# A change to a kernel

A Trainium2 kernel in raw Bass for eight cores. Each change is traced through the code before it is run; then its result is given, and at the end why.

## The inputs

From the reference program:

~~~python
D_MODEL = 1024
BATCH = 8
SEQ = 2048
DEPTH = 2
MEM_LEN = 256
XA_HEADS = 4
XA_HEAD_DIM = D_MODEL // XA_HEADS
D_FF = 2816
FOURIER_WIDTH = D_MODEL // 2
FOURIER_GROUPS = 4
FOURIER_GC = FOURIER_WIDTH // FOURIER_GROUPS
CONV_WIDTH = D_MODEL // 2
CONV_GROUPS = 4
CONV_GC = CONV_WIDTH // CONV_GROUPS
CONFORMER_K = 31
EVEN_IN = FOURIER_WIDTH + 2 * CONV_WIDTH
EVEN_MIX = FOURIER_WIDTH + CONV_WIDTH
SHORT_WIDTH = D_MODEL
SHORT_K = 3
N_EVEN = (DEPTH + 1) // 2
N_ODD = DEPTH // 2
N_NORMS = 8
EPS = 1e-6
HALF = 0.5
kernel_name = "hybrid_fourier_conformer_shortconv_encoder"
def setup_inputs(seed: int = 0) -> dict:
    key = jax.random.key(seed)
    ks = jax.random.split(key, 24)
    f32 = jnp.float32
    def nrm(k, shape, fan_in):
        return jax.random.normal(k, shape, f32) * (fan_in ** -0.5)
    def gain(k, shape):
        return 1.0 + 0.05 * jax.random.normal(k, shape, f32)
    def bias(k, shape):
        return 0.02 * jax.random.normal(k, shape, f32)
    return {
        "x": jax.random.normal(ks[0], (BATCH, SEQ, D_MODEL), f32),
        "mem": jax.random.normal(ks[1], (BATCH, MEM_LEN, D_MODEL), f32),
        "norm_g": gain(ks[2], (DEPTH, N_NORMS, D_MODEL)),
        "mem_norm_g": gain(ks[3], (DEPTH, D_MODEL)),
        "ffn_w_gate": nrm(ks[4], (DEPTH, 2, D_MODEL, D_FF), D_MODEL),
        "ffn_w_up": nrm(ks[5], (DEPTH, 2, D_MODEL, D_FF), D_MODEL),
        "ffn_w_down": nrm(ks[6], (DEPTH, 2, D_FF, D_MODEL), D_FF),
        "xa_wq": nrm(ks[7], (DEPTH, D_MODEL, D_MODEL), D_MODEL),
        "xa_wkv": nrm(ks[8], (DEPTH, D_MODEL, 2 * D_MODEL), D_MODEL),
        "xa_wo": nrm(ks[9], (DEPTH, D_MODEL, D_MODEL), D_MODEL),
        "ev_w_in": nrm(ks[10], (N_EVEN, D_MODEL, EVEN_IN), D_MODEL),
        "ev_fourier_w": nrm(ks[11], (N_EVEN, FOURIER_GROUPS, FOURIER_GC, FOURIER_GC), FOURIER_GC),
        "ev_dw_w": nrm(ks[12], (N_EVEN, CONFORMER_K, CONV_WIDTH), CONFORMER_K),
        "ev_dw_b": bias(ks[13], (N_EVEN, CONV_WIDTH)),
        "ev_gn_g": gain(ks[14], (N_EVEN, CONV_WIDTH)),
        "ev_gn_b": bias(ks[15], (N_EVEN, CONV_WIDTH)),
        "ev_w_out": nrm(ks[16], (N_EVEN, EVEN_MIX, D_MODEL), EVEN_MIX),
        "od_w_in": nrm(ks[17], (N_ODD, D_MODEL, 3 * SHORT_WIDTH), D_MODEL),
        "od_conv_w": nrm(ks[18], (N_ODD, SHORT_K, SHORT_WIDTH), SHORT_K),
        "od_w_out": nrm(ks[19], (N_ODD, SHORT_WIDTH, D_MODEL), SHORT_WIDTH),
    }
~~~

## The kernel

This version passes the check below. Parts that the changes do not touch are left out, as marked.

~~~python
import numpy as np
import concourse.bass as bass
import concourse.mybir as mybir
from concourse.bass_utils import run_bass_kernel_spmd
F32 = mybir.dt.float32
BF16 = mybir.dt.bfloat16
AF = mybir.ActivationFunctionType
ALU = mybir.AluOpType
AX = mybir.AxisListType
D = 1024
S = 2048
DFF = 2816
# ... lines 13 to 15 left out
TB = 512
# ... lines 17 to 66 left out
def panel_specs():
# ... lines 68 to 70 left out
    for l in range(L):
        for f in range(2):
            for j in range(NJ):
                for nm, gu in (("ffn_w_gate", "g"), ("ffn_w_up", "u")):
                    specs.append((("gu", l, f, j, gu), 1024,
# ... lines 76 to 142 left out
        self.before = before.at if before else {}
    def tick(self, *key):
        self.n += 1
        self.at[key] = self.n
        return 1
# ... lines 148 to 161 left out
class Ring:
# ... lines 163 to 166 left out
        self.before = before.at if before else {}
# ... lines 168 to 175 left out
    def take(self, w, key, sem=None, last=None):
        while self.nxt in self.held:
            self.nxt = (self.nxt + 1) % self.n
        i = self.nxt
        self.nxt = (i + 1) % self.n
        self.free(w, i)
        self.until[i] = (sem, last) if sem is not None else None
        self.at[key] = i
        return i
    def take_pair(self, w, key, sem, last):
        while True:
            p = (self.nxt + 1) // 2 % (self.n // 2)
            self.nxt = (2 * p + 2) % self.n
            if 2 * p not in self.held and 2 * p + 1 not in self.held:
                break
        for i in (2 * p, 2 * p + 1):
            self.free(w, i)
            self.until[i] = (sem, last)
        self.at[key] = p
        return p
    def take_pair_at(self, w, p, key, sem, last):
        for i in (2 * p, 2 * p + 1):
            self.free(w, i)
            self.until[i] = (sem, last)
        self.at[key] = p
        return p
KV_FROM = (0, 2, 6, 10, 16)
def panel_order():
    order = []
    for l in range(L):
        for hf in range(2):
            for j in range(NJ):
                order += [(("gu", l, 0, j, "g"), hf), (("gu", l, 0, j, "u"), hf)]
# ... lines 209 to 226 left out
        for hf in range(2):
            for j in range(NJ):
                order += [(("gu", l, 1, j, "g"), hf), (("gu", l, 1, j, "u"), hf)]
    return order
def build(before=None):
# ... lines 232 to 248 left out
    TS = [sb("ts%d" % i, OFF_X + i * 3072, [3, TB], BF16) for i in range(3)]
# ... lines 250 to 252 left out
    KP1 = [sb("kp1_%d" % i, OFF_X + 21504 + i * 2048, [TB], F32) for i in range(2)]
    KP5 = [sb("kp5_%d" % i, OFF_X + 25600 + i * 2048, [TB], F32) for i in range(2)]
    KU2 = [sb("ku2_%d" % i, OFF_X + 29696 + i * 2048, [TB], F32) for i in range(2)]
    KU3 = [sb("ku3_%d" % i, OFF_X + 33792 + i * 2048, [TB], F32) for i in range(2)]
# ... lines 257 to 259 left out
    SS = [sb("s%d" % i, OFF_S + i * 2048, [TB], F32) for i in range(2)]
# ... lines 261 to 269 left out
    PP = [nc.alloc_psum_tensor("pp%d" % i, [128, 2 * TB], F32) for i in range(4)]
    P = [PP[b // 2][:, (b % 2) * TB:(b % 2 + 1) * TB] for b in range(8)]
# ... lines 272 to 280 left out
    FE = ar("FE", 49152, [4, 4, TB], BF16)
# ... lines 282 to 284 left out
    AB = ar("AB", 98304, [4, 4, TB], BF16)
# ... lines 286 to 292 left out
    FB = [ar("FB%d" % i, 16384 + i * 4096, [4, TB], BF16) for i in range(2)]
# ... lines 294 to 321 left out
    mm = sem("mm")
# ... lines 323 to 328 left out
    gate = sem("gate")
# ... lines 330 to 336 left out
    ca = sem("copy_act")
    cd = sem("copy_dve")
# ... lines 339 to 374 left out
    bank = ring("bank", 8)
# ... lines 376 to 385 left out
    def tbs(tb):
        return slice(tb * TB, (tb + 1) * TB)
    def kk_(kk):
        return slice(kk * 128, (kk + 1) * 128)
    def panel(w, key, tag=0):
        n = where[key, tag]
        w.wait_ge(wsl[n % NSLOT], 16 * (n // NSLOT + 1))
        return SLOTS[n % NSLOT]
# ... lines 394 to 396 left out
    def feed(e, w, upto):
        while fed[0] < min(upto, len(order)):
            n = fed[0]
            if n >= NSLOT:
# ... lines 401 to 405 left out
                if was[0] == "gu":
# ... lines 407 to 448 left out
    def xn_ready(w, u, t0, t1):
        for t in range(t0, t1):
            if u == 0 and t < 8:
                by = cd if head_by_dve(t) else ca
                w.wait_ge(by, by["ht", t])
            elif turned_by_dve(u, t):
                w.wait_ge(xt[t % 4], xt[t % 4]["x", u, t])
            else:
                w.wait_ge(ca, ca["xt", u, t])
    def head_by_dve(t):
        return t in (0, 2)
    def square_sum(e, w, src, col, scale, key):
        s = sring.take(w, ("sq",) + key, sq, key)
# ... lines 462 to 492 left out
    def dve_pre(e, w, u, t):
# ... lines 494 to 499 left out
        i = xring.take(w, ("x", u, t))
        if u == 0 and t < 8:
            xring.until[i] = (mm, ("turn", t))
# ... lines 503 to 531 left out
    def tile_turn_pe(e, w, u, t, fixed):
# ... lines 533 to 535 left out
        if fixed:
            p = bank.take_pair_at(w, TURNS, ("xt", u, t), ca, ("xt", u, t))
        else:
            p = bank.take_pair(w, ("xt", u, t), ca, ("xt", u, t))
# ... lines 540 to 584 left out
            w.wait_ge(xnt, xnt["x", u, NT - 1 if u > 0 else 7])
            sp_gain(e, 1, subs[u + 1][1] * 8 + subs[u + 1][3], gt1, "pre", u + 1)
    def tail_act(e, w, u, n, last):
        if n == 1:
            act_sq_pre(e, w, u, last)
    def tail_pool(e, w, u, n, last):
        if n == 1:
            pool_pre(e, w, u, last)
    def tail_dve(e, w, u, n, last):
        if n == 1:
            dve_pre(e, w, u, last - 1)
        if n == 3:
            dve_pre(e, w, u, last)
    def tail_sp(e, w, u, last):
        sp_turn(e, w, u, last - 1)
        sp_turn(e, w, u, last)
    def chain_act(e, w, u, t, t0, half):
        act_sq_post(e, w, u, t, half)
        if u + 1 < NU and t > t0 and not held_post(u, t):
            act_sq_pre(e, w, u + 1, t - 1)
    def chain_pool(e, w, u, t, t0, half):
        pool_post(e, w, u, t, half)
        if u + 1 < NU and t > t0 and not held_post(u, t):
            pool_pre(e, w, u + 1, t - 1)
    def chain_dve(e, w, u, t, t0):
        if u + 1 < NU and t > t0 + 1:
            dve_pre(e, w, u + 1, t - 2)
        if not held_post(u, t):
            dve_post(e, w, u, t)
    def chain_sp(e, w, u, t, t0):
        if u + 1 < NU and t > t0 + 1:
            sp_turn(e, w, u + 1, t - 2)
        if subs[u][0] == "ffn":
            sp_store(e, w, u, t)
            if t + 4 < NT:
                sp_load(e, w, u, t + 4)
    def lo(hf):
        return slice(32 * hf, 32 * hf + 16)
    def hi(hf):
        return slice(32 * hf + 16, 32 * hf + 32)
    def tg(t):
        return slice(4 * t, 4 * t + 4)
    def part(groups, k0):
        return [XN[:, groups, k0 + k, :] for k in range(4)]
    def sums(sa):
        return [sa[:, :, k, :] for k in range(4)]
    def after_att(u, hf):
        return hf == 0 and u > 0 and subs[u - 1][0] == "att"
    def held_post(u, t):
        return subs[u][0] == "ffn" and (t == 7 or t == NT - 1 and u + 1 < NU and subs[u + 1][0] == "ffn")
    def late_tile(u, hf):
        if hf:
            return (u, 7)
        return (u - 1, NT - 1) if u > 0 else None
    def late_pre(u, hf):
        if after_att(u, hf):
            return range(11, NT)
        if hf:
            return range(6, 8) if u + 1 < NU else range(0)
        return range(NT - 2, NT) if u > 0 else range(0)
    def key_no(u, hf, j):
        return NJ * (2 * ffns.index(u) + hf) + j
    def half_sums_dve(e, w, u, hf):
        if u > 0 and hf == 0 and subs[u - 1][0] == "att":
            for t in range(2, 6):
                w.wait_ge(xs[t], xs[t][u - 1, t])
        xn_ready(w, u, 8 * hf, 8 * hf + 8)
        a11, a12 = XN[:, lo(hf), 0:4, :], XN[:, lo(hf), 4:8, :]
        a21, a22 = XN[:, hi(hf), 0:4, :], XN[:, hi(hf), 4:8, :]
        if hf == 1:
            w.wait_ge(mm, mm["p7", u, 0, NJ - 1])
        elif u > 0 and subs[u - 1][0] == "ffn":
            w.wait_ge(mm, mm["p7", u - 1, 1, NJ - 1])
        e.tensor_tensor(out=SA1[:, :, :, :], in0=a21, in1=a22, op=ALU.add).then_inc(ssum.h, ssum.tick(u, hf, 1))
        w.wait_ge(ssum, ssum[u, hf, 1])
        e.tensor_tensor(out=SA2[:, :, :, :], in0=SA1[:, :, :, :], in1=a11, op=ALU.subtract).then_inc(ssum.h, ssum.tick(u, hf, 2))
        e.tensor_tensor(out=a21, in0=a11, in1=a21, op=ALU.subtract).then_inc(ssum.h, ssum.tick(u, hf, 3))
        w.wait_ge(ssum, ssum[u, hf, 2])
        e.tensor_tensor(out=SA4[:, :, :, :], in0=a12, in1=SA2[:, :, :, :], op=ALU.subtract).then_inc(ssum.h, ssum.tick(u, hf, 4))
    def turn_pe(e, w, t):
        i = xring["x", 0, t]
        w.wait_ge(idl, 16)
        w.wait_ge(xnt, xnt["x", 0, t])
        p = bank.take_pair(w, ("turn", t), cd if head_by_dve(t) else ca, ("ht", t))
        for kk in range(8):
            ins = e.matmul(PP[p][:, kk_(kk)], lhsT=XNT[i][:, kk_(kk)], rhs=IDM[:, :], start=True, stop=True)
        ins.then_inc(mm.h, mm.tick("turn", t))
    def turned(p):
        return PP[p][:, :].rearrange("p (k a r) -> p k a r", k=8, a=4)
    def turn_act(e, w, t):
        w.wait_ge(mm, mm["turn", t])
        e.activation(out=xn_tile(t), in_=turned(bank["turn", t]), func=AF.Copy).then_inc(ca.h, ca.tick("ht", t))
    def turn_dve(e, w, t):
        w.wait_ge(mm, mm["turn", t])
        e.tensor_copy(out=xn_tile(t), in_=turned(bank["turn", t])).then_inc(cd.h, cd.tick("ht", t))
    def tile_sums_dve(e, w, t):
        def key(n):
            return (0, 0, n) if t == 7 else (0, 0, n, t)
        xn_ready(w, 0, t - 4, t - 3)
        xn_ready(w, 0, t, t + 1)
        a11, a12 = XN[:, tg(t - 4), 0:4, :], XN[:, tg(t - 4), 4:8, :]
        a21, a22 = XN[:, tg(t), 0:4, :], XN[:, tg(t), 4:8, :]
        s1, s2, s4 = SA1[:, tg(t - 4), :, :], SA2[:, tg(t - 4), :, :], SA4[:, tg(t - 4), :, :]
        e.tensor_tensor(out=s1, in0=a21, in1=a22, op=ALU.add).then_inc(ssum.h, ssum.tick(*key(1)))
        w.wait_ge(ssum, ssum[key(1)])
        e.tensor_tensor(out=s2, in0=s1, in1=a11, op=ALU.subtract).then_inc(ssum.h, ssum.tick(*key(2)))
        e.tensor_tensor(out=a21, in0=a11, in1=a21, op=ALU.subtract).then_inc(ssum.h, ssum.tick(*key(3)))
        w.wait_ge(ssum, ssum[key(2)])
        e.tensor_tensor(out=s4, in0=a12, in1=s2, op=ALU.subtract).then_inc(ssum.h, ssum.tick(*key(4)))
    def head_tiles(u, t):
        return (6 + 2 * t, 7 + 2 * t) if u == 0 and 1 <= t <= 4 else ()
    def ring_free(w, u, hf, j):
        n = key_no(u, hf, j)
        if n >= 3:
            v, h, jp = ffns[(n - 3) // (2 * NJ)], (n - 3) // NJ % 2, (n - 3) % NJ
            w.wait_ge(mm, mm["p4", v, h, jp])
        if hf == 0 and j < 3 and u > 0 and subs[u - 1][0] == "att":
            w.wait_ge(xs[j], xs[j][u - 1, j])
            w.wait_ge(xnt, xnt["x", u, 2])
    def col_sums_dve(e, w, u, hf, j):
        l, f = subs[u][1], subs[u][2]
        g, up = panel(w, ("gu", l, f, j, "g"), hf), panel(w, ("gu", l, f, j, "u"), hf)
        ts = TS[key_no(u, hf, j) % 3]
        ring_free(w, u, hf, j)
        e.tensor_tensor(out=ts[:, 2, :], in0=up[:, TB:2 * TB], in1=up[:, 0:TB], op=ALU.subtract).then_inc(tsum_a.h, tsum_a.tick(u, hf, j, 3))
        w.wait_ge(tsum_a, tsum_a[u, hf, j, 3])
        e.tensor_tensor(out=ts[:, 1, :], in0=ts[:, 2, :], in1=g[:, 0:TB], op=ALU.add).then_inc(tsum_a.h, tsum_a.tick(u, hf, j, 2))
        e.tensor_tensor(out=up[:, 0:TB], in0=up[:, 0:TB], in1=g[:, 0:TB], op=ALU.subtract).then_inc(tsum_b.h, tsum_b.tick(u, hf, j, 1))
        w.wait_ge(tsum_a, tsum_a[u, hf, j, 2])
        e.tensor_tensor(out=ts[:, 0, :], in0=g[:, TB:2 * TB], in1=ts[:, 1, :], op=ALU.subtract).then_inc(tsum_b.h, tsum_b.tick(u, hf, j, 4))
    def quarter(e, b, wt, mov, start):
        for k in range(4):
            ins = e.matmul(P[b], lhsT=wt[:, kk_(k)], rhs=mov[k], start=start and k == 0, stop=k == 3, skip_group_check=not start)
        return ins
    def p4_pe(e, w, u, hf, j):
        w.wait_ge(tsum_b, tsum_b[u, hf, j, 4])
        w.wait_ge(keep, keep["u3", u, hf, j])
# ... lines 722 to 741 stand in the diff
                quarter(e, b, ts[:, 1, :], sums(SA2), False).then_inc(mm.h, mm.tick("p6", u, hf, j))
                w.wait_ge(ssum, ssum[u, hf, 4])
                w.wait_ge(keep, keep["p5", u, hf, j])
                quarter(e, c, up[:, TB:2 * TB], sums(SA4), False).then_inc(mm.h, mm.tick("p3", u, hf, j))
                give(("gu", l, f, j, "g"), hf, "p3", u, hf, j)
                give(("gu", l, f, j, "u"), hf, "p3", u, hf, j)
                if j:
                    p4_pe(e, w, u, hf, j - 1)
                w.wait_ge(keep, keep["u2", u, hf, j])
                quarter(e, b, ts[:, 2, :], part(hi(hf), 0), False).then_inc(mm.h, mm.tick("p7", u, hf, j))
            for t in range(8 * hf, 8 * hf + 8):
                p = bank.take_pair(w, ("out", u, t), xres, (u, t))
                for nb in range(2):
                    for j in range(NJ):
                        w.wait_ge(prod, prod[u, j, t // 4])
                        w.wait_ge(wd[j], wd[j][u])
                        ins = e.matmul(P[2 * p + nb], lhsT=H[:, j, tr(t % 8)], rhs=WD[:, j, tbs(nb)], start=j == 0, stop=j == NJ - 1)
                    ins.then_inc(mm.h, mm.tick("out", u, t, nb))
                    if t == 8 * hf and nb == 0:
                        p4_pe(e, w, u, hf, NJ - 1)
                for h in head_tiles(u, t - 1):
                    tile_turn_pe(e, w, 0, h, False)
    def keep_act(e, w, name, dst, b, u, hf, j):
        w.wait_ge(mm, mm[{"p1": "p1", "p5": "p5", "u2": "p6", "u3": "p7"}[name], u, hf, j])
        e.activation(out=dst[:, :], in_=P[b], func=AF.Copy).then_inc(keep.h, keep.tick(name, u, hf, j))
    def silu_act(e, w, u, hf, j, second):
        tb = 2 * hf + second
        if second:
            w.wait_ge(mm, mm["p4", u, hf, j])
        else:
            w.wait_ge(comb, comb["c11", u, hf, j])
        s = sring.take(w, ("g", u, j, tb), prod, (u, j, tb))
        e.activation(out=SS[s][:, :], in_=P[bank["b" if second else "a", u, hf, j]], func=AF.Silu).then_inc(gate.h, gate.tick(u, j, tb))
    def ffn_act(e, w, u):
        if u > 0 and subs[u - 1][0] == "att":
            for t in range(5, 10):
                w.wait_ge(xs[t], xs[t][u - 1, t])
        for hf in range(2):
            for j in range(NJ):
                if j == 0 and after_att(u, hf):
                    act_sq_post(e, w, u - 1, NT - 1, False)
                    w.wait_ge(xnt, xnt["x", u, 9])
                if j in (1, 3) and late_pre(u, hf):
                    act_sq_pre(e, w, u + hf, late_pre(u, hf)[-2 if j == 1 else -1])
                if j >= 2:
                    w.wait_ge(comb, comb["c11", u, hf, j - 2])
                    w.wait_ge(comb, comb["c22", u, hf, j - 2])
                    w.wait_ge(comb, comb["c12", u, hf, j - 2])
                if u == 0 and hf == 1 and j == 0:
                    w.wait_ge(xnt, xnt["x", 0, NT - 1])
                b, c = bank["b", u, hf, j], bank["c", u, hf, j]
                keep_act(e, w, "p1", KP1[j % 2], b, u, hf, j)
                keep_act(e, w, "p5", KP5[j % 2], c, u, hf, j)
                keep_act(e, w, "u2", KU2[j % 2], b, u, hf, j)
                silu_act(e, w, u, hf, j, 0)
                if j:
                    silu_act(e, w, u, hf, j - 1, 1)
                if j >= 2:
                    w.wait_ge(prod, prod[u, j - 2, 2 * hf + 1])
                keep_act(e, w, "u3", KU3[j % 2], b, u, hf, j)
            silu_act(e, w, u, hf, NJ - 1, 1)
            for t in range(8 * hf, 8 * hf + 8):
                chain_act(e, w, u, t, 8 * hf, True)
                for h in head_tiles(u, t - 1):
                    tile_turn_act(e, w, 0, h)
                for h in head_tiles(u, t):
                    act_sq_pre(e, w, 0, h)
    def down_rows(j):
        return range(j - 1 + (j >= 9) + (j >= 15), j + (j >= 8) + (j >= 14)) if j < NJ - 1 else ()
    def ffn_pool(e, w, u, l, f):
        for hf in range(2):
            for j in range(NJ):
                if j == 0 and after_att(u, hf):
                    pool_post(e, w, u - 1, NT - 1, False)
                if hf == 0 and j:
                    if u > 0:
                        w.wait_ge(mm, mm["out", u - 1, NT - 1, 1])
                    for c in down_rows(j):
                        rows(e, ("row", "ffn_w_down", (l, f), c), WD[:, c, :], wd[c], (u,))
                freed(e, w, 2)
# ... lines 822 to 831 left out
    def h1_dve(e, w, u, hf, j):
        tb = 2 * hf + 1
        w.wait_ge(gate, gate[u, j, tb])
# ... lines 835 to 837 left out
    def ffn_dve(e, w, u):
        for hf in range(2):
            for j in range(NJ):
# ... lines 841 to 845 left out
                w.wait_ge(mm, mm["p2", u, hf, j])
                w.wait_ge(keep, keep["p1", u, hf, j])
# ... lines 848 to 855 left out
                w.wait_ge(gate, gate[u, j, 2 * hf])
# ... lines 857 to 883 left out
        for hf in range(2):
# ... lines 885 to 918 left out
    def norm_dve(e, w, l, mt):
        w.wait_ge(rstd, rstd["m", l, mt])
        w.wait_ge(mg, mg[l])
        i = xring.take(w, ("m", l, mt))
# ... lines 923 to 925 left out
    def norm_pe(e, w, l, mt):
        i = xring["m", l, mt]
        w.wait_ge(xnt, xnt["m", l, mt])
        p = bank.take_pair(w, ("mt", l, mt), ca, ("mt", l, mt))
# ... lines 930 to 936 left out
    def kv_pe(e, w, l, c):
        wt = panel(w, ("lin", "xa_wkv", l, c))
        for mt in range(2):
            w.wait_ge(ca, ca["mt", l, mt])
        b = bank.take(w, ("kv", l, c), ca, ("kv", l, c))
# ... lines 942 to 947 left out
    def scores_pe(e, w, l, h, part_):
        wt = [panel(w, ("wqt", l, 2 * h + dc)) for dc in range(2)]
        w.wait_ge(ca, ca["kv", l, 2 * h + 1])
        p = bank.take_pair_at(w, TURNS, ("aw", l, h, part_), ca, ("aw", l, h, part_))
# ... lines 952 to 965 left out
    def values_pe(e, w, l, h, mt):
        wt = [panel(w, ("row", "xa_wo", l, 2 * h + dc)) for dc in range(2)]
        w.wait_ge(ca, ca["kv", l, 8 + 2 * h + 1])
        p = bank.take_pair_at(w, TURNS, ("vw", l, h, mt), ca, ("vw", l, h, mt))
# ... lines 970 to 1009 left out
    def glu_pe(e, w, u, k, tb):
        wg = panel(w, ("lin", "ev_w_in", 0, 8 + k))
        wv = panel(w, ("lin", "ev_w_in", 0, 4 + k))
        xn_ready(w, u, 4 * tb, 4 * tb + 4)
        b = bank.take(w, ("g", u, k, tb), gate, (u, k, tb))
        group(e, P[b], [(wg[:, kk_(kk)], XN[:, 16 * tb:16 * tb + 16, kk, :]) for kk in range(8)]).then_inc(mm.h, mm.tick("g", u, k, tb))
        b = bank.take(w, ("u", u, k, tb), prod, (u, k, tb))
# ... lines 1017 to 1020 left out
    def glu_act(e, w, u, k, tb):
        w.wait_ge(mm, mm["g", u, k, tb])
        s = sring.take(w, ("g", u, k, tb), prod, (u, k, tb))
        e.activation(out=SS[s][:, :], in_=P[bank["g", u, k, tb]], func=AF.Sigmoid).then_inc(gate.h, gate.tick(u, k, tb))
    def glu_dve(e, w, u, k, tb):
        w.wait_ge(gate, gate[u, k, tb])
# ... lines 1027 to 1030 left out
        e.tensor_tensor(out=CC[:, 16 + tb * TB:16 + (tb + 1) * TB], in0=P[bank["u", u, k, tb]], in1=SS[s][:, :],
# ... lines 1032 to 1039 left out
    def spread_dve(e, w, k, h):
        pnl = panel(w, ("tz", k, h))
# ... lines 1042 to 1048 left out
    def fin_pe(e, w, g, tb):
        wt = panel(w, ("lin", "ev_w_in", 0, g))
        b = bank.take(w, ("uf", g, tb), ca, ("uf", g, tb))
# ... lines 1052 to 1059 left out
    def conv_pe(e, w, i, kb):
        w.wait_ge(blk, blk[i, 1])
        w.wait_ge(spread, spread[i, kb // 2])
        b = bank.take(w, ("cv", i, kb), ca if kb % 2 == 0 else cd, ("cv", i, kb))
# ... lines 1064 to 1074 left out
    def conv_dve(e, w, i, kb):
# ... lines 1076 to 1078 left out
        e.tensor_copy(out=YT[:, kb, :, :].rearrange("p b c -> p c b"), in_=P[bank["cv", i, kb]].rearrange("p (c b) -> p c b", c=8)
                      ).then_inc(cd.h, cd.tick("cv", i, kb))
    def back_dve(e, w, i):
        w.wait_ge(ca, ca["cv", i, 2])
        w.wait_ge(cd, cd["cv", i, 3])
# ... lines 1084 to 1096 left out
    def centre_pe(e, w, i):
        w.wait_ge(ones, ones["mean"])
        w.wait_ge(convb, convb[i])
        for tb in range(4):
            b = bank.take(w, ("mu", i, tb), cen, (i, tb))
# ... lines 1102 to 1111 left out
        for hf in range(2):
# ... lines 1113 to 1115 left out
    def scale_pe(e, w, i):
        for tb in range(4):
            w.wait_ge(cen2, cen2[i, tb // 2])
            b = bank.take(w, ("var", i, tb), lnv, (i, tb))
# ... lines 1120 to 1123 left out
        for hf in range(2):
# ... lines 1125 to 1131 left out
        for hf in range(2):
# ... lines 1133 to 1139 left out
        for hf in range(2):
# ... lines 1141 to 1144 left out
    def fold_dve(e, w, g):
# ... lines 1146 to 1153 left out
        for kind, op in ((0, ALU.add), (2, ALU.subtract)):
            e.tensor_tensor(out=FE[:, kind, g, :], in0=ev[:, 0:TB], in1=ev[:, H1:TB:-1], op=op).then_inc(fold_.h, fold_.tick("f", kind, g))
        e.tensor_copy(out=E5[:, g:g + 1], in_=ev[:, TB:TB + 1]).then_inc(fold_.h, fold_.tick("e5", g))
        w.wait_ge(fold_, fold_["o", g])
        e.tensor_tensor(out=FE[:, 1, g, 1:TB], in0=od[:, 1:TB], in1=od[:, H1 - 1:TB:-1], op=ALU.subtract).then_inc(fold_.h, fold_.tick("f", 1, g))
        e.tensor_tensor(out=FE[:, 3, g, 0:TB - 1], in0=od[:, 1:TB], in1=od[:, H1 - 1:TB:-1], op=ALU.add).then_inc(fold_.h, fold_.tick("f", 3, g))
        e.tensor_copy(out=FE[:, 3, g, TB - 1:TB], in_=od[:, TB:TB + 1]).then_inc(fold_.h, fold_.tick("all", g))
# ... lines 1161 to 1175 left out
    def channel_pe(e, w, g):
# ... lines 1177 to 1179 left out
        for tt in range(4):
            b = bank.take(w, ("ab", tt, g), ca if by_act(tt) else cd, ("ab", tt, g))
# ... lines 1182 to 1184 left out
    def middle_pe(e, w):
        b = bank.take(w, ("ab5",), ca, ("ab5",))
# ... lines 1187 to 1189 left out
        b = bank.take(w, ("fk",), ca, ("fk",))
# ... lines 1191 to 1202 left out
    def channel_dve(e, w, g):
        for tt in (1, 3):
            w.wait_ge(conv1, conv1[3]) if tt == 1 else w.wait_ge(scl, scl[3, 1])
            w.wait_ge(mm, mm["ab", tt, g])
            e.tensor_copy(out=AB[:, tt, g, :], in_=P[bank["ab", tt, g]]).then_inc(cd.h, cd.tick("ab", tt, g))
    def seq_pe(e, w, par):
        acc = []
        for g in range(4):
            acc.append(bank.take(w, ("fb", par, g), ca if by_act(g) else cd, ("fb", par, g)))
            bank.held.add(acc[g])
        for ki in range(2):
            kind = 2 * par + ki
            for ttp in range(2):
                wt = panel(w, ("dft", kind, ttp))
                for g in range(4):
                    for ti in range(2):
                        tt = 2 * ttp + ti
                        w.wait_ge(ca if by_act(tt) else cd, (ca if by_act(tt) else cd)["ab", tt, g])
# ... lines 1221 to 1224 left out
        if par == 0:
            w.wait_ge(ca, ca["ab5"])
            for g in range(4):
                e.matmul(P[acc[g]], lhsT=AB5[0:1, g, :], rhs=CB[0:1, CB_ALT:CB_ALT + TB], start=False, stop=True).then_inc(
# ... lines 1229 to 1240 left out
    def seq_dve(e, w, par):
        for g in (1, 3):
            seq_done(w, par, g)
            e.tensor_copy(out=FB[par][:, g, :], in_=P[bank["fb", par, g]]).then_inc(cd.h, cd.tick("fb", par, g))
    def fourier_pe(e, w, par):
        for g in range(4):
            w.wait_ge(ca if by_act(g) else cd, (ca if by_act(g) else cd)["fb", par, g])
            b = bank.take(w, ("ya", par, g, 0), ca, ("ya", par, g, 0))
            e.matmul(P[b], lhsT=CB[:, CB_FW + g * 128:CB_FW + (g + 1) * 128], rhs=FB[par][:, g, :], start=True, stop=True).then_inc(
                mm.h, mm.tick("ya", par, g, 0))
            b = bank.take(w, ("ya", par, g, 1), cd, ("ya", par, g, 1))
            e.matmul(P[b], lhsT=CB[:, CB_FWR + g * 128:CB_FWR + (g + 1) * 128], rhs=FB[par][:, g, :], start=True, stop=True).then_inc(
                mm.h, mm.tick("ya", par, g, 1))
        if par == 0:
            w.wait_ge(ca, ca["fk"])
            b = bank.take(w, ("yk",), cd, ("yk",))
# ... lines 1257 to 1263 left out
    def fourier_dve(e, w, par):
        for g in range(4):
            w.wait_ge(mm, mm["ya", par, g, 1])
            b = bank["ya", par, g, 1]
            if par == 0:
                ins = e.tensor_copy(out=YA[:, g, H1 + 2:S:2], in_=P[b][:, TB - 1:0:-1])
            else:
                ins = e.tensor_copy(out=YA[:, g, H1 + 1:S:2], in_=P[b][:, TB - 1::-1])
            ins.then_inc(cd.h, cd.tick("ya", par, g, 1))
        if par == 0:
            w.wait_ge(mm, mm["yk"])
            e.tensor_copy(out=YA[:, :, H1], in_=P[bank["yk",]][:, 0:4]).then_inc(cd.h, cd.tick("yk"))
    def even_pe(e, w, u, l):
# ... lines 1277 to 1325 left out
        for t in range(NT):
            p = bank.take_pair(w, ("out", u, t), xres, (u, t))
            for nb in range(2):
                beside_pe(e, w, u, l, t, nb)
                for n, kk in enumerate((4, 5, 6, 7, 0, 1, 2, 3)):
                    if kk < 4:
                        w.wait_ge(ca, ca["ya", 1, kk, 0])
                        w.wait_ge(cd, cd["ya", 1, kk, 1])
# ... lines 1334 to 1513 left out
    def odd_gated_pe(e, w, u, i, hf):
        wb = panel(w, ("lin", "od_w_in", 0, i), hf)
        for tb in (2 * hf, 2 * hf + 1):
            b = bank.take(w, ("b", i, tb), yo, (i, tb))
            group(e, P[b], [(wb[:, kk_(kk)], XN[:, 16 * tb:16 * tb + 16, kk, :]) for kk in range(8)]).then_inc(mm.h, mm.tick("b", i, tb))
        give(("lin", "od_w_in", 0, i), hf, "b", i, 2 * hf + 1)
    def odd_pe(e, w, u, l):
        for hf in range(2):
            for i in range(8):
                wc = panel(w, ("lin", "od_w_in", 0, 8 + i), hf)
                wv = panel(w, ("lin", "od_w_in", 0, 16 + i), hf)
                for tb in (2 * hf, 2 * hf + 1):
                    xn_ready(w, u, 4 * tb, 4 * tb + 4)
# ... lines 1527 to 1532 left out
                    b = bank.take(w, ("g", u, i, tb), gate, (u, i, tb))
                    group(e, P[b], [(wc[:, kk_(kk)], XN[:, 16 * tb:16 * tb + 16, kk, :]) for kk in range(8)]).then_inc(mm.h, mm.tick("g", u, i, tb))
                    b = bank.take(w, ("u", u, i, tb), prod, (u, i, tb))
# ... lines 1536 to 1545 left out
        for t in range(NT):
            p = bank.take_pair(w, ("out", u, t), xres, (u, t))
# ... lines 1548 to 1554 left out
    def odd_act(e, w, u, l):
        for hf in range(2):
            for i in range(8):
# ... lines 1558 to 1565 left out
                for tb in (2 * hf, 2 * hf + 1):
# ... lines 1567 to 1569 left out
                    s = sring.take(w, ("g", u, i, tb), prod, (u, i, tb))
                    e.activation(out=SS[s][:, :], in_=P[bank["g", u, i, tb]], func=AF.Copy).then_inc(gate.h, gate.tick(u, i, tb))
# ... lines 1572 to 1595 left out
    def odd_gated_dve(e, w, u, i, hf):
        tt = TT[i % 2]
        w.wait_ge(tap, tap[i, hf, 2])
        for tb in (2 * hf, 2 * hf + 1):
            w.wait_ge(mm, mm["b", i, tb])
            b = bank["b", i, tb]
            lo = tb * TB
            m = TB
            t0 = lo - (0 if hf == 0 else HS - 1)
            if tb == 1:
                m = TB - 1
                e.tensor_copy(out=BE[:, i:i + 1], in_=P[b][:, TB - 1:TB]).then_inc(yo.h, yo.tick("be", i))
            e.tensor_tensor(out=YO[:, i, lo:lo + m], in0=P[b][:, 0:m], in1=tt[:, t0:t0 + m], op=ALU.mult).then_inc(yo.h, yo.tick(i, tb))
        if hf == 1:
            e.tensor_tensor(out=YO[:, i, HS - 1:HS], in0=BE[:, i:i + 1], in1=tt[:, 0:1], op=ALU.mult).then_inc(yo.h, yo.tick("last", i))
    def odd_dve(e, w, u, l):
        for hf in range(2):
            for i in range(8):
# ... lines 1614 to 1622 left out
                for tb in (2 * hf, 2 * hf + 1):
                    if hf == 0 and i == 0:
                        tail_dve(e, w, u, 1 + 2 * tb, NT - 1)
                    w.wait_ge(gate, gate[u, i, tb])
                    w.wait_ge(mm, mm["u", u, i, tb])
                    s = sring["g", u, i, tb]
                    o = 1 + tb * TB if hf == 0 else 2 + tb * TB - HS
                    e.tensor_tensor(out=cv[:, o:o + TB], in0=P[bank["u", u, i, tb]], in1=SS[s][:, :], op=ALU.mult).then_inc(
# ... lines 1631 to 1644 left out
        for hf in range(2):
# ... lines 1646 to 1678 left out
    def scores_of_pe(e, w, u, l, s):
        p = bank.take_pair(w, ("sc", u, s), pn, (u, s))
        xn_ready(w, u, s, s + 1)
# ... lines 1682 to 1686 left out
    def probs_pe(e, w, u, l, t):
        w.wait_ge(pn, pn[u, t])
        p = bank.take_pair_at(w, TURNS, ("pt", u, t), ca, ("pt", u, t))
# ... lines 1690 to 1698 left out
    def out_pe(e, w, u, l, t):
        p = bank.take_pair(w, ("out", u, t), xres, (u, t))
# ... lines 1701 to 1715 left out
                tile_turn_pe(e, w, u, 13, True)
            if 1 <= s < NT:
                probs_pe(e, w, u, l, s - 1)
            if s >= 2:
                out_pe(e, w, u, l, s - 2)
            if s in (2, 3):
                tile_turn_pe(e, w, u, 12 + s, True)
        bank.held.clear()
    def exps_act(e, w, u, s):
        c = SA + 12 * (s % 4)
        p = bank["sc", u, s]
        w.wait_ge(rowmax, rowmax[u, s])
        for h in range(4):
            sl = PP[p][:, h * MEM:(h + 1) * MEM]
            e.activation(out=sl, in_=sl, func=AF.Exp, bias=st(c + h), accum_out=st(c + 4 + h)).then_inc(expo.h, expo.tick(u, s, h))
    def att_act(e, w, u, l):
        tile_turn_act(e, w, u, 12)
        tail_act(e, w, u, 1, NT - 1)
        tile_turn_act(e, w, u, 13)
        for s in range(NT + 2):
            if s in (3, 4):
                tile_turn_act(e, w, u, 11 + s)
            if 0 <= s - 3:
                act_sq_post(e, w, u, s - 3, False)
            if 0 <= s - 4:
                act_sq_pre(e, w, u + 1, s - 4)
            if s < NT:
                exps_act(e, w, u, s)
            if 0 <= s - 1 < NT:
                probs_act(e, w, u, l, s - 1)
    def maxima_dve(e, w, u, s):
        c = SA + 12 * (s % 4)
        w.wait_ge(mm, mm["sc", u, s, 1])
        e.tensor_reduce(out=st(c, 4), in_=heads(bank["sc", u, s]), axis=AX.X, op=ALU.max, negate=True).then_inc(
            rowmax.h, rowmax.tick(u, s))
    def probs_dve(e, w, u, l, t):
        c = SA + 12 * (t % 4)
        p = bank["sc", u, t]
        w.wait_ge(expo, expo[u, t, 3])
        e.reciprocal(out=st(c + 8, 4), in_=st(c + 4, 4)).then_inc(rsum.h, rsum.tick(u, t))
        w.wait_ge(rsum, rsum[u, t])
        if t >= 2:
            w.wait_ge(mm, mm["pt", u, t - 2])
        rs = st(c + 8, 4).rearrange("p (a b) -> p a b", b=1).to_broadcast([128, 4, MEM])
        e.tensor_tensor(out=PN[l][t % 2][:, :].rearrange("p (h m) -> p h m", h=4), in0=heads(p), in1=rs, op=ALU.mult).then_inc(
            pn.h, pn.tick(u, t))
    def att_dve(e, w, u, l):
        tail_dve(e, w, u, 1, NT - 1)
        for s in range(NT + 2):
            if s == 1:
                tail_dve(e, w, u, 3, NT - 1)
            if 0 <= s - 1 < NT:
                probs_dve(e, w, u, l, s - 1)
            if 0 <= s - 5 < 11:
                dve_pre(e, w, u + 1, s - 5)
            if s == 16:
                half_sums_dve(e, w, u + 1, 0)
            if s < NT:
                maxima_dve(e, w, u, s)
            if s == 17:
                col_sums_dve(e, w, u + 1, 0, 0)
            if 0 <= s - 3:
                dve_post(e, w, u, s - 3)
    def att_pool(e, w, u, l):
        tail_pool(e, w, u, 1, NT - 1)
        for s in range(NT + 2):
            if 0 <= s - 3:
                pool_post(e, w, u, s - 3, False)
            if 0 <= s - 4:
                pool_pre(e, w, u + 1, s - 4)
    def att_sp(e, w, u, l):
        tail_sp(e, w, u, NT - 1)
        sp_tables(e, w, u)
        for t in range(NT):
            if 1 <= t < 12:
                sp_turn(e, w, u + 1, t - 1)
            sp_store(e, w, u, t)
    with nc.Block() as block:
        @block.tensor
        def _(e):
# ... lines 1796 to 1801 stand in the diff
                elif kind == "att":
                    att_pe(e, w, u, l)
                elif l == 0:
                    even_pe(e, w, u, l)
                else:
                    odd_pe(e, w, u, l)
        @block.scalar
        def _(e):
            w = Waits(e)
            sp_gain(e, 1, 0, gt1, "pre", 0)
            for t in range(8):
                act_sq_pre(e, w, 0, t)
                if t == 2:
                    turn_act(e, w, 1)
                if t >= 4:
                    turn_act(e, w, t - 1)
            turn_act(e, w, 7)
            for u, (kind, l, f, _a, _b) in enumerate(subs):
                if kind == "ffn":
                    ffn_act(e, w, u)
                elif kind == "att":
                    att_act(e, w, u, l)
                elif l == 0:
                    even_act(e, w, u, l)
                else:
                    odd_act(e, w, u, l)
        @block.vector
        def _(e):
            w = Waits(e)
            e.memset(ONESC[:, :], 1.0 / 128.0).then_inc(ones.h, ones.tick("mean"))
            e.memset(st(NST - 1), -0.5).then_inc(ones.h, ones.tick("nh"))
            for t in range(8):
                dve_pre(e, w, 0, t)
                if t in (1, 3):
                    turn_dve(e, w, t - 1)
                if t >= 5:
                    tile_sums_dve(e, w, t - 1)
            col_sums_dve(e, w, 0, 0, 0)
            tile_sums_dve(e, w, 7)
            for u, (kind, l, f, _a, _b) in enumerate(subs):
                if kind == "ffn":
                    ffn_dve(e, w, u)
                elif kind == "att":
                    att_dve(e, w, u, l)
                elif l == 0:
                    even_dve(e, w, u, l)
                else:
                    odd_dve(e, w, u, l)
        @block.gpsimd
        def _(e):
            w = Waits(e)
            e.dma_start(out=IDM[:, :], in_=idd).then_inc(idl.h, 16)
# ... lines 1854 to 1860 stand in the diff
                if kind == "ffn":
                    ffn_pool(e, w, u, l, f)
                elif kind == "att":
                    att_pool(e, w, u, l)
                elif l == 0:
                    even_pool(e, w, u, l)
                else:
                    odd_pool(e, w, u, l)
        @block.sync
        def _(e):
            w = Waits(e)
            for t in range(8):
                load_head(e, w, t)
            e.dma_start(out=CF[:, :], in_=cfd).then_inc(cfl.h, 16)
            for u, (kind, l, f, _a, _b) in enumerate(subs):
                if kind == "ffn":
                    ffn_sp(e, w, u)
                elif kind == "att":
                    att_sp(e, w, u, l)
                elif l == 0:
                    even_sp(e, w, u, l)
                else:
                    odd_sp(e, w, u, l)
            for t in range(NT):
                w.wait_ge(yst[t], 16)
    return nc, made
_NC_CACHE = {}
def run(inputs, cores=NCORES, trace=False):
    inp = {k_: np.asarray(v, dtype=np.float32) for k_, v in inputs.items()}
    wflat = pack_weights(inp)
    cf, cb, gt = pack_consts(inp)
    if "nc" not in _NC_CACHE:
        _first, counts = build()
        _NC_CACHE["nc"], _again = build(counts)
    nc = _NC_CACHE["nc"]
    in_maps = []
    for b in range(cores):
        in_maps.append({
            "x": np.ascontiguousarray(inp["x"][b]),
            "mem": np.ascontiguousarray(inp["mem"][b]),
            "wflat": wflat, "cf": cf, "cb": cb, "gt": gt, "idm": np.eye(128, dtype=np.float32),
        })
    res = run_bass_kernel_spmd(nc, in_maps, core_ids=list(range(cores)), trace=trace)
    out = np.stack([np.asarray(res.results[b]["y"]) for b in range(cores)], axis=0)
    return out.astype(np.float32), res
def kernel(**inputs):
    out, _ = run(inputs)
    return out
~~~

## The check

Each version is built for the chip and then run in the instruction-level simulator with its race detector on. The run must end, and the outputs must be finite and agree with the reference within bounds. A version can fail by a data race, a semaphore race, a deadlock, NaN or inf, wrong values, a read of memory that it has not written, or a refusal by the build. The simulator fills memory that was never written with NaN and refuses most reads of bytes that still belong to an earlier tile. The race detector takes semaphore waits and drains, with what follows from them, as order. Queue order serves between TensorE's matmuls and transposes, except in the row-tile case below; on another engine it does not order a compute instruction's write after an earlier compute instruction's read, whatever the distance. It also counts as data races, when nothing orders them, two engines on one PSUM bank and 32-partition quadrant, reads included; two matmuls from different row tiles of one tiling mode into one bank and quadrant; and two Pool instructions in which different Q7 cores both read or both write the same 16 partitions, the cores being counted from each operand's start partition. A wait on an engine's compute instruction covers its earlier compute instructions. Most reads of SBUF or PSUM bytes last written under another tensor's name are refused, padding included.

## Change 1, to the kernel above

~~~diff
--- before.py
+++ after.py
@@ -722,20 +722,33 @@
         ts = TS[key_no(u, hf, j) % 3]
         b = bank["b", u, hf, j]
         quarter(e, b, ts[:, 0, :], part(hi(hf), 4), False).then_inc(mm.h, mm.tick("p4", u, hf, j))
+    def p1_pe(e, w, u, hf, j, g):
+        xn_ready(w, u, 8 * hf, 8 * hf + 4)
+        b = bank.take(w, ("b", u, hf, j), gate, (u, j, 2 * hf + 1))
+        quarter(e, b, g[:, 0:TB], part(lo(hf), 0), True).then_inc(mm.h, mm.tick("p1", u, hf, j))
+    def p2_pe(e, w, u, hf, j, g):
+        a = bank.take(w, ("a", u, hf, j), gate, (u, j, 2 * hf))
+        quarter(e, a, g[:, TB:2 * TB], part(lo(hf), 4), True).then_inc(mm.h, mm.tick("p2", u, hf, j))
+    def head_columns(u, hf):
+        return 2 if u == 0 and hf == 0 else 0
+    def head_column_pe(e, w, j):
+        g = panel(w, ("gu", 0, 0, j, "g"), 0)
+        p1_pe(e, w, 0, 0, j, g)
+        p2_pe(e, w, 0, 0, j, g)
     def ffn_pe(e, w, u, l, f):
         for hf in range(2):
             for j in range(NJ):
                 g, up = panel(w, ("gu", l, f, j, "g"), hf), panel(w, ("gu", l, f, j, "u"), hf)
                 ts = TS[key_no(u, hf, j) % 3]
-                xn_ready(w, u, 8 * hf, 8 * hf + 4)
-                b = bank.take(w, ("b", u, hf, j), gate, (u, j, 2 * hf + 1))
-                quarter(e, b, g[:, 0:TB], part(lo(hf), 0), True).then_inc(mm.h, mm.tick("p1", u, hf, j))
+                if j >= head_columns(u, hf):
+                    p1_pe(e, w, u, hf, j, g)
+                b = bank["b", u, hf, j]
                 c = bank.take(w, ("c", u, hf, j), prod, (u, j, 2 * hf))
                 w.wait_ge(ssum, ssum[u, hf, 1])
                 w.wait_ge(tsum_b, tsum_b[u, hf, j, 1])
                 quarter(e, c, up[:, 0:TB], sums(SA1), True).then_inc(mm.h, mm.tick("p5", u, hf, j))
-                a = bank.take(w, ("a", u, hf, j), gate, (u, j, 2 * hf))
-                quarter(e, a, g[:, TB:2 * TB], part(lo(hf), 4), True).then_inc(mm.h, mm.tick("p2", u, hf, j))
+                if j >= head_columns(u, hf):
+                    p2_pe(e, w, u, hf, j, g)
                 w.wait_ge(ssum, ssum[u, hf, 2])
                 w.wait_ge(tsum_a, tsum_a[u, hf, j, 2])
                 w.wait_ge(keep, keep["p1", u, hf, j])
@@ -1796,6 +1809,8 @@
             w = Waits(e)
             for t in range(8):
                 turn_pe(e, w, t)
+                if t in (5, 6):
+                    head_column_pe(e, w, t - 5)
             for u, (kind, l, f, _a, _b) in enumerate(subs):
                 if kind == "ffn":
                     ffn_pe(e, w, u, l, f)
@@ -1854,7 +1869,7 @@
             feed(e, w, 2)
             for t in range(8):
                 pool_pre(e, w, 0, t)
-                if t == 3:
+                if t == 2:
                     feed(e, w, 4)
             feed(e, w, NSLOT)
             for u, (kind, l, f, _a, _b) in enumerate(subs):
~~~

### Trace

1. The diff, hunk by hunk.
   - New `p1_pe` and `p2_pe` hold the old p1 and p2 code: XN reads, a take of bank "b" or "a", and an mm tick.
   - `head_columns` gives 2 for u=0, hf=0, else 0. `head_column_pe` waits for the panel g of column j, then runs p1 and p2.
   - `ffn_pe` skips p1 and p2 for those two columns, reads `b = bank["b", u, hf, j]`, and still takes "c" itself.
   - The tensor block calls `head_column_pe` for j=0 after turn 5 and for j=1 after turn 6.
   - The Pool block issues `feed(e, w, 4)` at t==2 in place of t==3.

2. Operands of the early p1 and p2. `part(lo(0), 0)` is `XN[:, 0:16, 0..3, :]` and `part(lo(0), 4)` is chunks 4..7; with `tg(t) = 4t..4t+4` these are tiles 0 to 3. `p1_pe` calls `xn_ready(w, 0, 0, 4)`, which waits cd for tiles 0 and 2 and ca for tiles 1 and 3. p2 follows on the same engine with those waits already passed. Does DVE rewrite these tiles while PE reads? `tile_sums_dve` writes `a21`, at `tg(t)` for t=4..7, and the SA buffers; `a11` and `a12` at `tg(t - 4)` are only read. That part closes.

3. Can `xn_ready` at the early place hang? ht 3 is `turn_act(e, w, 3)`, run by ACT at t=4 after mm turn 3, which PE issued before turn 5. ht 0 and ht 2 are `turn_dve` at DVE's t=1 and t=3, ht 1 is ACT at t=2. None needs anything of PE beyond turn 3. No hang here.

4. Panel operands. `panel_order` starts with g0, u0, g1, u1 for hf 0, so `panel(w, ("gu", 0, 0, 0, "g"), 0)` is n=0 and j=1 gives n=2. `feed(e, w, 2)` covers n=0 and 1; `feed(e, w, 4)` at t==2 covers n=2 and 3. `panel` waits `wsl[n % NSLOT]` for 16. Does DVE alter g before p1 reads it? `col_sums_dve` writes `ts` and `up[:, 0:TB]` only; g is an input. The bytes are those the old p1 read. The earlier feed on Pool does not depend on PE for n < NSLOT as far as the printed `if n >= NSLOT` shows. Closed.

5. Bank order before the change. `take_pair` uses `p = (self.nxt + 1) // 2 % (self.n // 2)` with n=8, then `nxt = 2p + 2` mod 8. Eight turns give pairs 0,1,2,3,0,1,2,3 and return to nxt 0 (taking a start of 0). Column 0 then takes b=0, c=1, a=2, column 1 takes b=3, c=4, a=5, and column 2 takes b=6, c=7, a=0. Bank 0 for column 2 waits gate (0, 0, 1), whose p4 was issued within column 1. So a reuse distance of eight banks spans the needed PE work, and the old order runs.

6. Bank order after the change, from nxt 0.
   - Turns 0 to 3: pairs 0,1,2,3, nxt 0. Turn 4: pair 0, nxt 2. Turn 5: pair 1, nxt 4.
   - `head_column_pe(0)`: b takes bank 4, a takes bank 5, nxt 6. Their earlier owner is turn 2, freed by cd ht 2.
   - Turn 6: `(6 + 1) // 2 = 3`, banks 6 and 7, nxt 0; freed by ht 3.
   - `head_column_pe(1)`: b takes bank 0, a takes bank 1, nxt 2; freed by ca ht 4, ACT at t=5.
   - Turn 7: `(2 + 1) // 2 = 1`, banks 2 and 3, nxt 4; freed by ca ht 5.

   All of these owners can finish, so PE gets through the head.

7. First trip of `ffn_pe`, u=0, hf=0, j=0. `j >= head_columns(u, hf)` is 0 >= 2, so p1 is skipped; `b = bank["b", 0, 0, 0]` is 4. Then `c = bank.take(w, ("c", u, hf, j), prod, (u, j, 2 * hf))` runs with nxt 4. The question is whether bank 4 is skipped because it is in use. `take` passes over a bank only `while self.nxt in self.held`; the new functions never add to `held`, and no printed line of the head does. So c takes bank 4, the bank that holds p1 of this same column.

8. What `self.free(w, 4)` waits for. The body of `free` is left out, but `take` stores `self.until[i] = (sem, last)`, and `p1_pe` stored `gate, (u, j, 2 * hf + 1)`, that is (gate, (0, 0, 1)). The use of `before` supplies counts for ticks that later blocks make. That gate tick comes from `silu_act(e, w, u, hf, j - 1, 1)`, run by ACT in its column 1, after `w.wait_ge(mm, mm["p4", u, hf, j])` for column 0.

9. Can p4 of column 0 come without PE passing this take? `p4_pe(e, w, u, hf, j - 1)` is called by `ffn_pe` only within j=1, later in the same PE program. Even before that, ACT needs `mm["p5", 0, 0, 0]` in `keep_act(e, w, "p5", ...)`, and p5 is the quarter directly after the c take. The gate ticks in the order (0,0,0), (0,1,0), (0,0,1), so PE would wait for gate 3 while ACT stops before the first tick. The gate has no earlier increments to satisfy it: ACT's head program runs square sums and turns only. A cycle: PE at the c take waits on ACT's gate, ACT waits on p5 from PE.

10. Does the cycle depend on the unseen start of the ring? Between b of column 0 and c of column 0 the takes are b and a, pair, b and a, pair: eight banks, exactly one full turn from the same even position. An odd start is rounded to even by the first `take_pair`. The meeting is the same for any start with no held banks.

11. Weighing. The sums, panels and tile waits of steps 2 to 4 hold. The fault of steps 7 to 9 is certain on every schedule, at the first `ffn_pe` column, and comes before any wrong value could be stored. If `free` somehow did not wait, c would overwrite p1's bank; but the printed `until` entry exists to make it wait. The forecast is a deadlock: PE waits for gate (0, 0, 1) before it can issue the matmuls that this gate needs.

Verdict before the run: it deadlocks (chance of passing: 4 in 100).

### Result

The version deadlocked.

~~~text
DeadlockException: Deadlock detected!
simulate(): machine quiescent with 5 timeline(s) still parked — deadlock:
  Core 0: ACT waits for PE, PE waits for ACT.
  Core 0: ACT is stuck at I-14800 (EventSemaphore, just before kernel.py:779): s_mm (Sem100) is 12 and must be >= 13. PE I-281 (Matmult, kernel.py:717) would add 1, but comes 6 instructions after I-275, where PE is stuck; 1954 more instructions would add to it.
  Core 0: PE is stuck at I-275 (EventSemaphore, just before kernel.py:717): s_gate (Sem122) is 0 and must be >= 3. ACT I-14806 (Activation, kernel.py:787) would add 1, but comes 6 instructions after I-14800, where ACT is stuck; 399 more instructions would add to it.
  Core 0: PL is stuck at I-24885 (EventSemaphore, just before kernel.py:409): s_mm (Sem100) is 12 and must be >= 15. PE I-281 (Matmult, kernel.py:717) would add 1, but comes 6 instructions after I-275, where PE is stuck; 1954 more instructions would add to it.
  Core 0: SP is stuck at I-26999 (EventSemaphore, just before kernel.py:578): s_mm (Sem100) is 12 and must be >= 112. PE I-281 (Matmult, kernel.py:717) would add 1, but comes 6 instructions after I-275, where PE is stuck; 1954 more instructions would add to it.
  Core 0: DVE is stuck at I-18875 (EventSemaphore, just before kernel.py:868): s_mm (Sem100) is 12 and must be >= 15. PE I-281 (Matmult, kernel.py:717) would add 1, but comes 6 instructions after I-275, where PE is stuck; 1954 more instructions would add to it.
~~~

## Trying a fix

Steps 7 to 9 found this fault. PE I-275 at line 717 is the "c" take of column 0, which wants s_gate 3 with 0 present. ACT wants s_mm 13, which PE I-281, p5, would supply. The early banks must be passed over until their columns run.

~~~diff
--- before.py
+++ after.py
@@ -727,13 +727,15 @@
         b = bank.take(w, ("b", u, hf, j), gate, (u, j, 2 * hf + 1))
         quarter(e, b, g[:, 0:TB], part(lo(hf), 0), True).then_inc(mm.h, mm.tick("p1", u, hf, j))
+        return b
     def p2_pe(e, w, u, hf, j, g):
         a = bank.take(w, ("a", u, hf, j), gate, (u, j, 2 * hf))
         quarter(e, a, g[:, TB:2 * TB], part(lo(hf), 4), True).then_inc(mm.h, mm.tick("p2", u, hf, j))
+        return a
     def head_columns(u, hf):
         return 2 if u == 0 and hf == 0 else 0
     def head_column_pe(e, w, j):
         g = panel(w, ("gu", 0, 0, j, "g"), 0)
-        p1_pe(e, w, 0, 0, j, g)
-        p2_pe(e, w, 0, 0, j, g)
+        bank.held.add(p1_pe(e, w, 0, 0, j, g))
+        bank.held.add(p2_pe(e, w, 0, 0, j, g))
     def ffn_pe(e, w, u, l, f):
         for hf in range(2):
@@ -741,4 +743,6 @@
                 g, up = panel(w, ("gu", l, f, j, "g"), hf), panel(w, ("gu", l, f, j, "u"), hf)
                 ts = TS[key_no(u, hf, j) % 3]
+                if head_columns(u, hf) and j == head_columns(u, hf) + 1:
+                    bank.held.clear()
                 if j >= head_columns(u, hf):
                     p1_pe(e, w, u, hf, j, g)
@@ -763,4 +767,6 @@
                 w.wait_ge(keep, keep["u2", u, hf, j])
                 quarter(e, b, ts[:, 2, :], part(hi(hf), 0), False).then_inc(mm.h, mm.tick("p7", u, hf, j))
+            if head_columns(u, hf):
+                bank.nxt = (bank.nxt + 2) % bank.n
             for t in range(8 * hf, 8 * hf + 8):
                 p = bank.take_pair(w, ("out", u, t), xres, (u, t))
~~~

With banks 4, 5, 0 and 1 held, c0 and c1 take 6 and 7, column 2 takes 2, 3 and 6, and b3 takes 7; their owners need only columns 0 and 1. At column 3 the hold ends, after p4 of column 1. Stepping `nxt` by 2 before the output pairs restores the old positions for later code. Risks are a left-out DVE wait before an early prod tick, or another fault that the deadlock hid; both look small. Chance of passing: 86 in 100.

The patched version passed the check.

The run confirms that holding banks 4, 5, 0 and 1 ends the cycle; the patched version was not run on a chip. Early p1 and p2 stay, but reuse is tighter: b of column 3 now needs prod (0, 1, 0), before it prod (0, 0, 0). The `bank.nxt` step and the clear at column 3 were not tested alone. "PE I-275 at line 717" is inexact: it stands before that line, the matmul in `quarter`.

## Why change 1 failed

The deciding rule is the code's ring reuse: `take` moves `nxt` on and passes over a bank only if it is in `held`. Before the change the next take of a column's "b" bank was "a" two columns later, eight takes on, with that column's p4 already issued by `p4_pe(e, w, u, hf, j - 1)`. The change put one full turn of the ring between b and c of the same column.

A chip would hang too: both waits are real semaphore waits, and the Trainium skill's page on debugging hangs names unsatisfiable waits as a cause (not run).

The trace in hindsight. Steps 6 to 9 decided it, and step 10's eight banks, 2+2+2+2, recount. Step 9's "square sums and turns only" overlooks ACT's first head call, `sp_gain(e, 1, 0, gt1, "pre", 0)`; its conclusion stands, since the message shows s_gate at 0. The mm count of 12 is made up of 8 turns plus 2 p1 and 2 p2.

Step 8 rested on the left-out body of `free`; PE's wait for gate 3 bears out that it waits on the stored `until` entry. Step 4's feed rested on partly unseen lines. PE reaching the c take shows that the early g panels arrived, and the patched version keeps the same feed.

To carry over. When takes from a rotating bank ring are moved earlier, rerun the ring by hand through the moved takes and the later ones, until every bank they meet has the owner it had before. Check for each take that the bank it meets is not freed by work which that same take still holds back.
